# Transformer layer with three gated attention branches and top-4 mixture of experts

A Trainium2 kernel in raw Bass, and a series of changes to it. Each change is traced through the code, then its result is given.

The kernel runs as separate instruction streams for SP, GpSimd, PE, Activation and Vector, ordered against one another by semaphores. SP streams weight chunks into the ring slots of one SBUF arena; during the front phase six of these slots serve the projections while the other attention buffers lie further up in the arena. For each of twelve attention units PE writes scores to PSUM banks 2 and 3, Vector moves them to SBUF, adding a bias for the units of kind A and B, and takes row maxima, Activation exponentiates with row sums, and PE turns the probabilities into banks 6 and 7, from which they are copied into `pT`, and multiplies them by the values. The inverse row sums enter through `scaled_ident`, the right operand of the turning products. After the merge, output projection and routing, the 32 experts run in a loop of gathered gate/up and down products, and a runtime loop handles overflow blocks.

## The inputs

The reference program's inputs, by name, type and shape:

~~~text
x: float32 [1, 256, 1024]
mem: float32 [1, 256, 1024]
attn_norm_g: float32 [1, 1024]
mem_norm_g: float32 [1, 1024]
w_in: float32 [1, 1024, 7424]
w_mem_kv: float32 [1, 1024, 1024]
na_rpb: float32 [1, 8, 15, 31]
t5_rel_bias: float32 [32, 12]
w_branch_a: float32 [1, 512, 1024]
w_branch_b: float32 [1, 256, 1024]
w_branch_c: float32 [1, 512, 1024]
w_out: float32 [1, 1024, 1024]
ffn_norm_g: float32 [1, 1024]
router_w: float32 [1, 1024, 32]
router_b: float32 [1, 32]
expert_w_gate_up: float32 [1, 32, 1024, 2048]
expert_b_gate_up: float32 [1, 32, 2048]
expert_w_down: float32 [1, 32, 1024, 1024]
expert_b_down: float32 [1, 32, 1024]
final_norm_g: float32 [1024]
~~~

## The kernel

This version passes the check below. Parts that the changes do not touch are left out, as marked.

~~~python
import math
from contextlib import ExitStack
import numpy as np
import concourse.bass as bass
from concourse import mybir
F32 = mybir.dt.float32
F32R = mybir.dt.float32r
I32 = mybir.dt.int32
ALU = mybir.AluOpType
ACT = mybir.ActivationFunctionType
AX_X = mybir.AxisListType.X
P = 128
D = 1024
KC = D // P
S = 256
T = S // P
MEM = 256
GRID_W, WIN_COLS, WIN_ROWS = 64, 16, 8
NA_HEADS, HD = 8, 64
DIL = (1, 4, 16)
DIL_WINDOW = (128, 512, 2048)
GROUP_HEADS = 4
DIL_HEADS = GROUP_HEADS * len(DIL)
MEM_HEADS, MEM_HD = 4, 128
T5_BUCKETS, T5_MAX_DIST = 32, 1024
EXPERTS, TOP_K = 32, 4
ALPHA, LIMIT, EPS = 1.702, 7.0, 1e-6
NEG = -1e30
SENTINEL = -3e38
REPLACED = -3.2e38
NO_SLOT = 4096.0
BLK = 64
CHUNK = 2048
RING = 20
FRONT_RING = 6
SPLIT_SLOT = 6
SCORE_SLOT = 8
SECOND_SPLIT_SLOT = 10
FRONT_SLOT = 12
FRONT_WORK = 22784
LATE_PARTS = (39, 41)
IMAGES = 3
EXPERT_CHUNKS = 12
MAX_OVERFLOW = S * TOP_K // BLK
REL = 2 * S
IMG = 2 * P + 2
SLOTS_W = 256
FRONT = ([("mem", i) for i in range(4)] + [("in", i) for i in (15, 16)] + [("in", i) for i in range(15)]
# ... lines 49 to 52 left out
NF = len(FRONT)
OUT0 = NF - 4
LAST_A, ONLY_B = FRONT.index(("branch_a", 1)), FRONT.index(("branch_b", 0))
WIDE = (("mem", 2), ("in", 4), ("in", 12), ("in", 17), ("in", 19), ("in", 25))
WIDE_FIRST = [i for i, chunk in enumerate(FRONT) if chunk in WIDE]
WIDE_LAST = [i + 1 for i in WIDE_FIRST]
assert all(FRONT[i + 1] == (FRONT[i][0], FRONT[i][1] + 1) for i in WIDE_FIRST)
PLAIN = [sum(not kind.startswith("branch") for kind, _ in FRONT[:i]) for i in range(NF + 1)]
MERGE_BANK = (6, 7, 2, 3)
UNITS = [("C", 0, 0), ("C", 1, 0)] + [("A", j, 0) for j in range(4)] + [("B", j, g) for j in range(2) for g in range(3)]
NU = len(UNITS)
OUTPUT_OF = [0, 1, 2, 3, 4, 5, 6, 6, 6, 7, 7, 7]
LAST_OF_B = (8, 11)
SCALE_AT = {2: 0, 3: 1, 4: 2, 5: 3, 6: 4, 7: 5, 8: 6, 11: 7}
TURN_LAG, PV_LAG = 3, 4
WARM = 18
STEP_AFTER = {6: 0, 7: 1, 10: 2, 11: 3, 12: 4, 13: 5, 18: 6, 19: 7, 20: 8, 22: 9, 23: 10, 24: 11, 27: 12, 28: 13, 29: 14,
              30: 15}
T5_STORE_AFTER = 11
STEP_SLOT = {s: i for i, s in STEP_AFTER.items()}
DOWN_BIAS_AT = {9: (0, 0), 10: (0, 1), 11: (1, 0), 12: (1, 1)}
IMAGE_AFTER = {u: 9 if u < 2 + IMAGES else STEP_SLOT[u - IMAGES] + FRONT_RING for u in range(2, NU)}
EARLY_AFTER = {36: 0, 38: 4, 39: 6, 40: 8, 41: 10}
FIRST_LAP = {2: 38, 12: 38, 14: 40, 18: 41, 16: NF}
FIRST_LONG = 4
LENT_TO = 5
LENT = (EXPERT_CHUNKS * LENT_TO + 2, EXPERT_CHUNKS * LENT_TO + 3)
QK_DONE, QKV_DONE = {"C": 6, "A": 10, "B": 18}, {"C": 6, "A": 12, "B": 21}
QKT = {0: 0, 1: 2, 2: 4, 3: 6, 6: 8, 7: 10, 8: 12, 9: 14, 10: 16, 11: 18, 15: 20, 16: 22}
V_COL = {4: 0, 5: 256, 12: 512, 13: 768, 14: 1024}
Q_SCALE = {0: HD ** -0.5, 1: HD ** -0.5, 6: HD ** -0.5, 7: HD ** -0.5, 8: HD ** -0.5,
           15: MEM_HD ** -0.5, 16: MEM_HD ** -0.5}
GATE_BRANCH = {**{i: (1, i - 17) for i in range(17, 21)}, **{i: (0, i - 25) for i in range(25, 29)},
               **{i: (1, i - 21) for i in range(21, 25)}}
def own_parity(u):
    kind, _, g = UNITS[u]
    return kind == "B" and g > 0
def image_rows(u):
    kind, j, g = UNITS[u]
    return 2 * j if kind == "A" else NA_HEADS + g * GROUP_HEADS + 2 * j
def unit_blocks(u):
    kind, j, g = UNITS[u]
    if kind == "A":
        return j, 4 + j, 128 * j
    b = g * 2 + j
    return 8 + b, 14 + b, 512 + 128 * b
PART_PAIRS = ((0, 0), (1, 0), (0, 1))
def output_blocks(o):
    kind, j, _ = UNITS[last_unit_of(o)]
    return {"C": (20 + 2 * j, 2), "A": (j, 1), "B": (16 + j, 1)}[kind]
def gate_up_chunk(n):
    return EXPERT_CHUNKS * n - 4 if n else 0
def down_chunk(n):
    return gate_up_chunk(n + 1) + KC if n + 1 < EXPERTS else EXPERT_CHUNKS * EXPERTS - 4
def transfers():
    short, long, down = [(j, 2) for j in range(0, KC, 2)], [(0, 4), (4, 4)], [(KC, 2), (KC + 2, 2)]
    end_down = [(KC, 2), (KC + 2, 1), (KC + 3, 1)]
    order = [(0, *t) for t in short]
    for n in range(1, EXPERTS):
        lent = [(0, 4), (4, 2), (6, 1), (7, 1)]
        order += [(n, *t) for t in (lent if n == LENT_TO else long if FIRST_LONG <= n < EXPERTS - 1 else short)]
        order += [(n - 1, *t) for t in (down if n < EXPERTS - 1 else end_down)]
    order += [(EXPERTS - 1, *t) for t in end_down]
    c, out = 0, {}
    for e, j, m in order:
        out[c] = (e, j, m)
        c += m
    return out
TRANSFERS = transfers()
def last_unit_of(o):
    return max(u for u in range(NU) if OUTPUT_OF[u] == o)
def build(nc, t):
# ... lines 125 to 132 left out
    t5_scratch = nc.dram_tensor("t5_scratch", [DIL_HEADS, REL], F32, kind="Internal").ap()
    with ExitStack() as ctx:
        def sb(name, shape, dt=F32):
            return ctx.enter_context(nc.sbuf_tensor(name, shape, dt))
        def sem(name):
            return ctx.enter_context(nc.semaphore(name))
# ... lines 139 to 148 left out
        earlier, ones = until_ranked[:, 256:256 + P], until_ranked[:, 256 + P:512]
        rb = sb("router_b_sb", [P, EXPERTS])
        stack4 = sb("stack4", [P, EXPERTS])
        pick_raw = sb("pick_raw", [P, 2, EXPERTS + 1])
        sumsq = sb("sumsq", [P, 4, T])
        rstd = sb("rstd", [P, 4, T])
        row_max = sb("row_max", [P, NU, 4])
        neg_max = sb("neg_max", [P, 8, 4])
        exp_sum = sb("exp_sum", [P, NU, 4])
        inv_sum = sb("inv_sum", [P, 8, 4])
        ovf = sb("ovf", [P, MAX_OVERFLOW + 1], I32)
        b_tmp = sb("b_tmp", [P, 2, 4])
        base = -(-nc.sbuf_base // 64) * 64
        FRONT0, MOE0 = FRONT_SLOT * CHUNK, RING * CHUNK
        arena = nc.alloc_sbuf_tensor_at("arena", [P, FRONT0 + FRONT_WORK], F32, offset=base)
        ring = arena[:, 0:RING * CHUNK].rearrange("p (r c) -> p r c", r=RING)
        def split_at(name, at, *dims):
            return nc.alloc_sbuf_tensor_at(name, [P, *dims], F32R, offset=base + 4 * at)
        def area(off, *dims):
            n = int(np.prod(dims))
            assert off + n <= FRONT0 + FRONT_WORK
            flat = arena[:, off:off + n]
            if len(dims) == 2:
                return flat.rearrange("p (a b) -> p a b", a=dims[0])
            if len(dims) == 3:
                return flat.rearrange("p (a b c) -> p a b c", a=dims[0], b=dims[1])
            if len(dims) == 4:
                return flat.rearrange("p (a b c d) -> p a b c d", a=dims[0], b=dims[1], c=dims[2])
            return flat
        pT = area(FRONT0, 2, 2, 2, S)
        image = area(FRONT0 + 2048, IMAGES, 2, IMG)
        na_mask = area(FRONT0 + 2048 + IMAGES * 2 * IMG, 4, GRID_W // 2)
        v = area(FRONT0 + 4352, T, 1280)
        mv = area(FRONT0 + 6912, T, MEM_HEADS * MEM_HD)
        qkT = area(FRONT0 + 8192, 24, S)
        mkT = area(FRONT0 + 14336, MEM_HEADS, MEM)
        scaled_ident = area(FRONT0 + 15360, 2, 4, P)
        gates = area(FRONT0 + 16384, T, D)
        onehot = area(FRONT0 + 4352, REL)[0:T5_BUCKETS + 3, :]
        t5_in = area(FRONT0 + 4864, DIL_HEADS)[0:T5_BUCKETS + 3, :]
        mem_raw = area(FRONT0, T, D)
        mem_n = area(FRONT0 + 16384, T, D)
        t5_rows = area(FRONT0 + 16384, REL)[0:DIL_HEADS, :]
# ... lines 192 to 198 left out
        def parts_at(i):
            return late_parts[:] if i in LATE_PARTS else w_parts[i % 2][:]
        def gate_cols(buf, lo, width):
            if buf:
                return gates[:, :, lo:lo + width]
            half = v[:, :, 0:512] if lo >= 512 else mv
            return half[:, :, lo % 512:lo % 512 + width]
        XT = nc.alloc_sbuf_tensor_at("gathered_T", [P, 2, KC, 2 * BLK], F32, offset=h_at)
        bias_raw = nc.alloc_sbuf_tensor_at("bias_raw", [P, 2, 512], F32, offset=h_at + 4 * 2 * KC * 2 * BLK)
        bias_parts = nc.alloc_sbuf_tensor_at("bias_parts", [P, 2, 512], F32R, offset=h_at + 4 * (2 * KC * 2 * BLK + 2 * 512))
        place = [MOE0]
        def moe(*dims):
            at = place[0]
            place[0] += int(np.prod(dims))
            return area(at, *dims)
# ... lines 214 to 216 left out
        WT = moe(2, S)
        ends_le = area(place[0], MAX_OVERFLOW, EXPERTS)
        gate_c, up_c = moe(512), moe(512)
        iota, part_sums = moe(BLK), moe(T, 4)
        assert place[0] <= FRONT0 + 18688
        router_parts = area(place[0], S)
        sig = moe(512)
        y_sb, aT = moe(512), moe(4, P)
        wT_sel = moe(S)[0:EXPERTS, :]
        pick = split_at("pick", place[0], 2, 2 * BLK)
        moe(2 * 2 * BLK)
        until_routed = area(place[0], 512)
        logits, top8, replaced = moe(T, 40), moe(T, 8), moe(T, 40)
        mask, neg_top = moe(T, EXPERTS), moe(T)
        prob, prob_m, w_sum, w_inv = moe(T, EXPERTS), moe(T, EXPERTS), moe(T), moe(T)
        tmp_a, tmp_b, count = moe(T, EXPERTS), moe(T, EXPERTS), moe(EXPERTS)
        w_sel, keys = moe(T, EXPERTS), moe(T, EXPERTS + 4)
        okeys = moe(T, EXPERTS)
        extra, ends = moe(EXPERTS), moe(EXPERTS)
        ovf_f = moe(MAX_OVERFLOW)
        final_g, far_iota, b_dn = x[:, 0, :], x[:, 1, :], x[0:EXPERTS, 1, :]
        final = xn[:]
        ps = ctx.enter_context(nc.psum_tensor("ps", [P, 8, 512], F32))
        landed = [sem(f"landed{i}") for i in range(RING)]
        lent_in = {c: sem(f"lent_in{c}") for c in LENT}
        sums_open = sem("sums_open")
        first_in, t5_in_done, consts_in = sem("first_in"), sem("t5_in_done"), sem("consts_in")
# ... lines 244 to 261 left out
        h_high, h_low = sem("h_high"), sem("h_low")
        sums_ready = sem("sums_ready")
        sq_done, std_ready = sem("sq_done"), sem("std_ready")
        probs_exp = sem("probs_exp")
        front_evac, wide_done = sem("front_evac"), sem("wide_done")
        scores_ready, scores_drained = sem("scores_ready"), sem("scores_drained")
        max_ready, exp_done, scale_ready = sem("max_ready"), sem("exp_done"), sem("scale_ready")
        probs_turned, pT_dve, pT_act = sem("probs_turned"), sem("pT_dve"), sem("pT_act")
        pv_done, out_high, out_low = sem("pv_done"), sem("out_high"), sem("out_low")
        merged_ready = sem("merged_ready")
        router_ps, top_ready = sem("router_ps"), sem("top_ready")
        mask_ready, rank_ps, wsel_ready = sem("mask_ready"), sem("rank_ps"), sem("wsel_ready")
        wT_ps, wT_ok = sem("wT_ps"), sem("wT_ok")
# ... lines 275 to 285 left out
        def front_landed(eng, i):
            eng.wait_ge(landed[i % FRONT_RING], 16 * (i // FRONT_RING + 1))
        def ring_slot(c):
            return (c + SCORE_SLOT) % RING
        def front_fills(r):
            return len(range(r, NF, FRONT_RING)) if r < FRONT_RING else 0
        x_flat = x[:].rearrange("p t c -> p (t c)")
        bias_flat = bias_raw[:].rearrange("p b c -> p (b c)")
        lent_pieces = {LENT[0]: [bias_flat[:, 0:512], bias_flat[:, 512:1024], until_ranked[:], until_routed],
                       LENT[1]: [x_flat[:, 512 * i:512 * (i + 1)] for i in range(4)]}
        def piece(c, i):
            return lent_pieces[c][i] if c in LENT else ring[:, ring_slot(c), 512 * i:512 * (i + 1)]
        def fills_through(c):
            return front_fills(ring_slot(c)) + sum(ring_slot(b) == ring_slot(c) for b in TRANSFERS if b <= c and b not in LENT)
        ALL_CHUNKS = EXPERTS * EXPERT_CHUNKS
        def overflow_fills(j):
            return front_fills(ring_slot(j)) + sum(ring_slot(c) == ring_slot(j) for c in TRANSFERS if c not in LENT) + 1
        def by_row(dst, tt):
            return dst[:, tt, :].rearrange("p (a q) -> p a q", a=KC)
        def rows_of(src, tt):
            return src[:, tt, :].rearrange("p (q a) -> p a q", a=KC)
        def bcast(ap, axis, n):
            dims = [list(d) for d in ap.ap]
            return bass.AP(ap.tensor, ap.offset, dims[:axis] + [[0, n]] + dims[axis:])
        def reversed_tiles(ap):
            dims = [list(d) for d in ap.ap]
            step, n = dims[-1]
            return bass.AP(ap.tensor, ap.offset + (P - 1) * step, dims[:-1] + [[P * step, n // P], [-step, P]])
# ... lines 314 to 322 left out
        def _(sp):
            def load_weights(e, j, m, r):
                if j < KC:
                    src = w_gu[bass.ds(e, 1), :, j * CHUNK:(j + m) * CHUNK].rearrange("o p c -> (o p) c")
                else:
                    first = (j - KC) % 2 * CHUNK
                    src = w_dn[bass.ds(e, 1), :, (j - KC) // 2, first:first + m * CHUNK].rearrange("o p c -> (o p) c")
                sp.dma_start(ring[:, r:r + m, :].rearrange("p r c -> p (r c)"), src).then_inc(landed[r], 16)
            for tt in range(T):
                sp.dma_start(mem_raw[:, tt, :], t["mem"].rearrange("b (t p) d -> (b p) t d", p=P)[:, tt, :]).then_inc(mem_in[tt], 16)
            sp.dma_start(ident[:], t["ident"]).then_inc(first_in, 16)
            sp.dma_start(g_rows[:], t["g_rows"]).then_inc(first_in, 16)
            for i in range(NF):
# ... lines 336 to 356 left out
                if i == 0:
                    sp.dma_start(dst[:, 0:KC // 2], src[:, 0:KC // 2]).then_inc(first_half_in, 16)
                    dst, src = dst[:, KC // 2:], src[:, KC // 2:]
                sp.dma_start(dst, src).then_inc(landed[i % FRONT_RING], 16)
                if i in EARLY_AFTER:
                    if i == 36:
                        sp.wait_ge(pv_done, NU)
                    if i == 38:
                        sp.wait_ge(branch_evac, 4)
# ... lines 366 to 369 left out
                if i == FRONT_RING - 1:
                    sp.dma_start(na_mask[:], t["na_mask"]).then_inc(consts_in, 16)
                    sp.dma_start(earlier, t["earlier"]).then_inc(consts_in, 16)
                    sp.dma_start(stack4[:], t["stack4"]).then_inc(consts_in, 16)
                    sp.dma_start(pick_raw[:], t["pick"]).then_inc(consts_in, 16)
                    sp.dma_start(rw, t["router_w"].rearrange("l (k p) e -> (l p) k e", p=P)).then_inc(consts_in, 16)
                    sp.dma_start(rb[:], bass.AP(t["router_b"].tensor, 0, [[0, P], [1, EXPERTS]])).then_inc(consts_in, 16)
                if i == T5_STORE_AFTER:
                    sp.wait_ge(t5_copied, 1)
# ... lines 379 to 389 left out
            def load_bias():
                for part in range(2):
                    for h in range(2):
                        row = EXPERTS * (2 * part + h)
                        sp.dma_start(bias_raw[row:row + EXPERTS], b_gu[0].rearrange("e (b h c) -> h e b c", b=2, h=2)[h]
                                     ).then_inc(bias_in, 16)
            sp.wait_ge(merged_ready, 4)
            sp.dma_start(iota, bass.AP(t["iota"].tensor, 0, [[0, P], [1, BLK]])).then_inc(iota_in, 16)
            for c, used in FIRST_LAP.items():
                sp.wait_ge(chunk_used, used)
                if used == NF:
                    load_bias()
                load_weights(*TRANSFERS[c], ring_slot(c))
            def lend(c, first, n, place):
                e, j, _ = TRANSFERS[c]
                src = w_gu[bass.ds(e, 1), :, j * CHUNK + 512 * first:j * CHUNK + 512 * (first + n)].rearrange("o p c -> (o p) c")
                sp.dma_start(place, src).then_inc(lent_in[c], 16)
            sp.wait_ge(normed, 3)
            sp.wait_ge(tile_normed, 1)
            sp.wait_ge(sums_open, 1)
            lend(LENT[1], 0, 4, x_flat)
            lend(LENT[0], 2, 1, until_ranked[:])
            sp.wait_ge(bias_ready, 1)
            lend(LENT[0], 0, 2, bias_flat)
            for c, (_, _, m) in TRANSFERS.items():
# ... lines 415 to 421 left out
                if c == gate_up_chunk(LENT_TO + 2):
                    assert c - RING + m > LENT[1]
                    sp.dma_start(b_dn, t["expert_b_down"].rearrange("l e c -> (l e) c")).then_inc(b_dn_in, 16)
                    sp.dma_start(final_g, bass.AP(t["final_norm_g"].tensor, 0, [[0, P], [1, D]])).then_inc(final_g_in, 16)
            sp.wait_ge(routed, 1)
            n_over = sp.value_load(ovf[0:1, MAX_OVERFLOW:MAX_OVERFLOW + 1], min_val=0, max_val=MAX_OVERFLOW)
            with sp.If(0 < n_over):
                sp.dma_start(far_iota, bass.AP(t["iota"].tensor, 0, [[0, P], [1, D]])).then_inc(iota_in, 16)
                with sp.Fori(0, MAX_OVERFLOW) as b:
                    with sp.If(b < n_over):
                        e_b = sp.value_load(ovf[0:1, bass.ds(b, 1)], min_val=0, max_val=EXPERTS - 1)
                        sp.wait_ge(chunk_used, b * EXPERT_CHUNKS + (NF + ALL_CHUNKS))
                        for j in range(0, EXPERT_CHUNKS, 2):
                            load_weights(e_b, j, 2, ring_slot(j))
# ... lines 436 to 453 left out
        def _(pe):
            def mm(out, lhsT, rhs, start, stop, **kw):
                return nc.tensor.matmul(out, lhsT, rhs, start=start, stop=stop, **kw)
            def turn(src, m, first_bank):
# ... lines 458 to 467 left out
            pe.wait_ge(first_in, 32)
            nc.tensor.transpose(ps[:, 6, 0:4 * KC], g_rows[:], ident[0:4 * KC, 0:4 * KC]).then_inc(gcols_ps, 1)
            turn(mem_n, 0, 0)
            def head_scores(u):
# ... lines 472 to 486 left out
                            if own_parity(u):
                                last = mm(out[:, 0:P], qkT[rows, qb, of_tile], qkT[rows, kb, of_tile], True, True)
                            else:
                                last = mm(out, qkT[rows, qb, of_tile], qkT[rows, kb, :], True, True)
                last.then_inc(scores_ready, 1)
            def turn_probs(u):
                o = OUTPUT_OF[u]
                pe.wait_ge(scale_ready, o + 1)
                if u == 0:
                    pe.wait_ge(t5_copied, 1)
                else:
                    pe.wait_ge(pT_dve, u)
                    pe.wait_ge(pT_act, u)
                for hh in range(2):
                    if own_parity(u):
                        for tt in range(T):
                            last = mm(ps[:, 6 + hh, tt * P:(tt + 1) * P], scores[:, u % 4, hh, tt, 0:P],
                                      scaled_ident[:, o % 2, 2 * hh + tt, :], True, True)
                        continue
                    for kt in range(T):
                        for tt in range(T):
                            last = mm(ps[:, 6 + hh, kt * S + tt * P:kt * S + (tt + 1) * P],
                                      scores[:, u % 4, hh, tt, kt * P:(kt + 1) * P], scaled_ident[:, o % 2, 2 * hh + tt, :],
                                      True, True)
                last.then_inc(probs_turned, 1)
            def attend(u):
                kind, j, g = UNITS[u]
                o = OUTPUT_OF[u]
                pe.wait_ge(pT_dve, u + 1)
                pe.wait_ge(pT_act, u + 1)
                pe.wait_ge(front_evac, QKV_DONE[kind])
                if o >= 2:
                    pe.wait_ge(out_low, o - 1)
                for kt in range(T):
                    for hh in range(2):
                        rhs = pT[:, u % 2, hh, kt, :]
                        if kind == "C":
                            continue
                        _, _, vc = unit_blocks(u)
                        if kind == "B":
                            for qt in range(T):
                                of_tile = slice(qt * P, (qt + 1) * P)
                                if own_parity(u) and qt != kt:
                                    continue
                                turned_probs = pT[:, u % 2, hh, 0 if own_parity(u) else kt, of_tile]
                                last = mm(ps[64 * hh:64 * hh + 64, 4 + o % 2, of_tile], v[:, kt, vc + 64 * hh:vc + 64 * hh + 64],
                                          turned_probs, (kt, qt, g) == (0, 0, 0), g == 2, skip_group_check=True)
                            continue
                        last = mm(ps[64 * hh:64 * hh + 64, 4 + o % 2, 0:S], v[:, kt, vc + 64 * hh:vc + 64 * hh + 64], rhs,
                                  kt == 0 and g == 0, kt == T - 1 and (kind == "A" or g == 2))
                if kind == "C":
                    for hh in range(2):
                        for kt in range(T):
                            h = 2 * j + hh
                            last = mm(ps[:, 4 + o % 2, hh * S:(hh + 1) * S], mv[:, kt, h * P:(h + 1) * P],
                                      pT[:, u % 2, hh, kt, :], kt == 0, kt == T - 1)
                last.then_inc(pv_done, 1)
            def turn_x1(s):
                pe.wait_ge(front_evac, PLAIN[OUT0 + s + 1])
                for k in range(2):
                    for tt in range(T):
                        last = nc.tensor.transpose(ps[:, 2 + s, k * S + tt * P:k * S + (tt + 1) * P],
                                                   x[:, tt, (2 * s + k) * P:(2 * s + k + 1) * P], ident[:])
                last.then_inc(x1_turned, 1)
            def router_part(s):
                pe.wait_ge(x1T_dve if s % 2 else x1T_act, s // 2 + 1)
                for k in range(2):
                    last = mm(ps[32 * s:32 * s + EXPERTS, 6, 0:S], rw[:, 2 * s + k, :], x1T[:, 2 * s + k, :], k == 0, k == 1)
                return last
            def parts_of_chunk(i, a, k, kc):
                if a == 0 and k % (kc // 2) == 0:
                    pe.wait_ge(high_ready, 2 * i + 1 + k // (kc // 2))
                if a == 2 and k == 0:
                    pe.wait_ge(low_ready, i + 1)
# ... lines 561 to 676 left out
            def open_with_x(tt, hn):
                return mm(ps[:, 4 + 2 * tt + hn, :], ident[:], x[:, tt, 512 * hn:512 * (hn + 1)], True, False, skip_group_check=True)
            def open_half_with_x(half):
                cols = slice(256 * half, 256 * half + 256)
                mm(ps[:, 7, cols], ident[:], x[:, 1, 512 + 256 * half:768 + 256 * half], half == 0, False, skip_group_check=True)
# ... lines 682 to 697 left out
            def gather_half(half, width, bank=3):
                for k in range(4):
                    for tt in range(T):
                        last = mm(ps[:, bank, k * P:k * P + width], xn[:, tt, (4 * half + k) * P:(4 * half + k + 1) * P],
                                  P_pair[:, tt, 0:width], tt == 0, tt == T - 1)
                last.then_inc(gathered, 1)
# ... lines 704 to 712 left out
            def bias_rows(pick_slot, first=True):
                for b in range(2):
                    mm(ps[:, b, :], pick[:, pick_slot, :], bias_parts[:, b, :], first, False, skip_group_check=True)
            def gate_up(weights, k, xt, first=False):
                for b in range(2):
                    for h in range(2):
# ... lines 719 to 722 left out
            def turn_weights():
                for tt in range(T):
                    last = nc.tensor.transpose(ps[:, 3, tt * P:(tt + 1) * P], PW[:, tt, :], ident[:])
                last.then_inc(WT_ps, 1)
            def turn_act():
                for f in range(4):
                    last = nc.tensor.transpose(ps[:, 2, f * P:(f + 1) * P], sig.rearrange("p (q f) -> p f q", f=4)[:, f, :], ident[:])
                last.then_inc(aT_ps, 1)
            def down(slot, j, bank):
                for kk in range(2):
                    k = 2 * (j - KC) + kk
# ... lines 734 to 742 left out
            def add_down_bias(tt, hn):
                pe.wait_ge(b_dn_in, 16)
                mm(ps[:, 4 + 2 * tt + hn, :], wT_sel[:, tt * P:(tt + 1) * P], b_dn[:, 512 * hn:512 * (hn + 1)],
                   False, False, skip_group_check=True)
            pe.wait_ge(P_ready, 1)
            pe.wait_ge(normed, 3)
            pe.wait_ge(tile_normed, 1)
            gather_half(0, 2 * BLK)
            gather_half(1, 2 * BLK, 2)
            def weights_landed(c):
                if c in LENT:
                    pe.wait_ge(lent_in[c], {LENT[0]: 48, LENT[1]: 16}[c])
                else:
                    pe.wait_ge(landed[ring_slot(c)], 16 * fills_through(c))
            def down_products(n, bank):
                pe.wait_ge(aT_ready, n + 1)
                for j in range(KC, EXPERT_CHUNKS):
                    c = down_chunk(n) + j - KC
                    if c in TRANSFERS:
                        weights_landed(c)
                    down(ring_slot(c), j, bank)
# ... lines 764 to 810 left out
            def close_second_last():
                pe.wait_ge(y_ready, EXPERTS - 1)
                scatter((EXPERTS - 2) % 2)
                pe.wait_ge(PW_ready, EXPERTS)
                turn_weights()
# ... lines 816 to 854 left out
        def _(act):
            def square_sums(src, junk, m, arrive=None):
# ... lines 857 to 862 left out
                nc.scalar.activation(rstd[:, m, :], sumsq[:, m, :], ACT.Sqrt, scale=1.0 / D, bias=eps[:, 0:1]
                                     ).then_inc(std_ready, 1)
            def high_of_turned(parts, turn_no, gain, banks, first=0):
                for q, bank in enumerate(banks, first):
                    act.wait_ge(turned, 4 * turn_no + q + 1)
# ... lines 868 to 874 left out
            def high_part(i):
                front_landed(act, i)
                if i >= 2:
                    act.wait_ge(chunk_used, i - 1)
                for h in range(2):
                    half = slice(h * CHUNK // 2, (h + 1) * CHUNK // 2)
                    nc.scalar.copy(parts_at(i)[:, 0, half], ring[:, i % FRONT_RING, half]).then_inc(high_ready, 1)
# ... lines 882 to 890 left out
            def exps(u):
                kind, j, g = UNITS[u]
                o = OUTPUT_OF[u]
                act.wait_ge(max_ready, o + 1)
                for hh in range(2):
                    for tt in range(T):
                        p = scores[:, u % 4, hh, tt, 0:P if own_parity(u) else S]
                        last = nc.scalar.activation(p, p, ACT.Exp, bias=neg_max[:, o, 2 * hh + tt:2 * hh + tt + 1],
                                                    accum_out=exp_sum[:, u, 2 * hh + tt:2 * hh + tt + 1])
                last.then_inc(exp_done, 1)
            def move_wide(i, tt):
                kind, n = FRONT[i - 1]
                src = ps[:, (PLAIN[i - 1] + tt) % 2, :]
                if kind == "mem":
                    e = nc.scalar.copy(mv[:, tt, :], src)
                elif n in V_COL:
                    e = nc.scalar.copy(v[:, tt, V_COL[n]:V_COL[n] + 512], src)
                else:
                    buf, c = GATE_BRANCH[n]
                    act.wait_ge(t5_saved, 16)
                    e = nc.scalar.activation(gate_cols(buf, c * 256, 512)[:, tt, :], src, ACT.Sigmoid)
                e.then_inc(front_evac, 1)
            for i, (kind, n) in enumerate(FRONT):
                if i == 1:
                    high_of_turned(hHL, 1, 1, range(4, 8))
                if i in WIDE_LAST:
                    act.wait_ge(wide_done, WIDE_LAST.index(i) + 1)
                    move_wide(i, 0)
                merging = ONLY_B < i < OUT0
                if i + 2 < NF and not merging:
                    high_part(i + 2)
                if i - 1 in STEP_AFTER and STEP_AFTER[i - 1] in LAST_OF_B:
                    exps(STEP_AFTER[i - 1])
                if i in WIDE_LAST:
                    act.wait_ge(chunk_used, i + 1)
                    move_wide(i, 1)
# ... lines 927 to 991 left out
            act.wait_ge(rstd_ready, 1)
            nc.scalar.mul(by_row(xn, 1), rows_of(x, 1), rstd[:, 2, 1:2]).then_inc(tile_normed, 1)
            act.wait_ge(top_ready, 1)
            for tt in range(T):
# ... lines 996 to 998 left out
            nc.scalar.copy(bias_parts[:], bias_raw[:]).then_inc(bias_high, 1)
            def move_gathered(half, xt, width, count_before, bank=3):
                act.wait_ge(gathered, count_before + 1)
                for k in range(4):
                    c = 4 * half + k
                    last = nc.scalar.mul(xt[:, c, 0:width], ps[:, bank, k * P:k * P + width],
                                         g_cols[:, 3 * KC + c:3 * KC + c + 1])
                last.then_inc(XT_ready, 1)
            for half in range(2):
                move_gathered(half, XT[:, 0], 2 * BLK, half, 3 - half)
            def move_weights(n, wt_slot):
                act.wait_ge(WT_ps, n + 2)
                nc.scalar.copy(WT[:, wt_slot, :], ps[:, 3, 0:S]).then_inc(WT_ready, 1)
            def sigmoid(n):
                act.wait_ge(gate_ready, n + 1)
                nc.scalar.activation(sig, gate_c, ACT.Sigmoid, scale=ALPHA).then_inc(sig_ready, 1)
            def move_down(chunks, bank):
                act.wait_ge(chunk_used, chunks + NF)
                nc.scalar.copy(y_sb, ps[:, bank, :]).then_inc(y_ready, 1)
            for n in range(EXPERTS):
                if n:
                    move_weights(n - 1, (n - 1) % 2)
                if n + 2 < EXPERTS:
                    move_gathered(n % 2, XT[:, (n // 2 + 1) % 2], 2 * BLK, n + 2)
                sigmoid(n)
                if n:
                    move_down(down_chunk(n - 1) + 4, 3)
            move_weights(EXPERTS - 1, (EXPERTS - 1) % 2)
            n_over = act.value_load(ovf[0:1, MAX_OVERFLOW:MAX_OVERFLOW + 1], min_val=0, max_val=MAX_OVERFLOW)
            with act.If(0 < n_over):
                with act.Fori(0, MAX_OVERFLOW) as b:
                    with act.If(b < n_over):
                        for half in range(2):
                            move_gathered(half, XT[:, 0], BLK, b * 2 + (EXPERTS + half))
                        move_weights(b + EXPERTS, 1)
                        sigmoid(b + EXPERTS)
                        move_down(b * EXPERT_CHUNKS + (ALL_CHUNKS + EXPERT_CHUNKS), 3)
            nc.scalar.activation(b_tmp[:, 0, 0:1], eps[:], ACT.Sqrt)
            for tt in range(T):
                for h in range(2):
                    cols = slice(512 * h, 512 * h + 512)
                    act.wait_ge(sums_done, 2 * tt + h + 1)
                    last = nc.scalar.activation(final[:, tt, cols], ps[:, 4 + 2 * tt + h, :], ACT.Square,
# ... lines 1042 to 1048 left out
        def _(dve):
            vec = nc.vector
            links = [0]
            def link(i):
                links[0] += 1
                i.then_inc(dve_chain, 1)
                dve.wait_ge(dve_chain, links[0])
            def normalise(src, dst, m):
                dve.wait_ge(std_ready, m + 1)
                link(vec.reciprocal(rstd[:, m, :], rstd[:, m, :]))
                for tt in range(T):
                    last = vec.tensor_scalar(dst[:, tt, :], src[:, tt, :], rstd[:, m, tt:tt + 1], None, ALU.mult)
                last.then_inc(normed, 1)
            def low_of_turned(parts, turn_no, gain, banks, first=0):
                for q, bank in enumerate(banks, first):
                    dve.wait_ge(h_high, 4 * turn_no + q + 1)
# ... lines 1065 to 1074 left out
            def merge(y, gate_buf, lo, width, add):
                m, g = xn[:, :, lo:lo + width], gate_cols(gate_buf, lo, width)
                if not add:
                    return vec.tensor_tensor(m, g, y, ALU.mult)
                link(vec.tensor_tensor(g, g, y, ALU.mult))
                return vec.tensor_tensor(m, m, g, ALU.add)
# ... lines 1081 to 1098 left out
            for i, (kind, n) in enumerate(FRONT):
# ... lines 1100 to 1114 left out
                if kind == "out":
# ... lines 1116 to 1125 left out
                    if n == 3:
                        dve.wait_ge(square_parts, 4)
                        vec.tensor_reduce(sumsq[:, 2, :], part_sums, AX_X, ALU.add).then_inc(sums_ready, 1)
                if i in STEP_AFTER:
                    s = STEP_AFTER[i]
                    if s < NU:
                        kind_u, j, g = UNITS[s]
                        dve.wait_ge(scores_ready, s + 1)
                        if s >= 4:
                            dve.wait_ge(probs_turned, s - 3)
                        if kind_u != "C":
                            b = (s - 2) % IMAGES
                            dve.wait_ge(image_in[b], 16 * ((s - 2) // IMAGES + 1))
                        for tt in range(T):
                            src = ps[:, 2:4, tt * S:(tt + 1) * S]
                            dst = scores[:, s % 4, :, tt, :]
                            if kind_u == "C":
                                last = vec.tensor_copy(dst, src)
                            elif own_parity(s):
                                rel = image[:, b, :, 0:S + 2].rearrange("p h (j e) -> p h j e", e=2)[:, :, 0:P, 1]
                                last = vec.tensor_tensor(dst[:, :, 0:P], src[:, :, 0:P], rel, ALU.add)
                            else:
                                rel = image[:, b, :, 1 - tt:1 - tt + S].rearrange("p h (j e) -> p h e j", e=2)
                                by_parity = "p h (e j) -> p h e j"
                                last = vec.tensor_tensor(dst.rearrange(by_parity, e=2), src.rearrange(by_parity, e=2), rel, ALU.add)
                        last.then_inc(scores_drained, 1)
                        dve.wait_ge(scores_drained, s + 1)
                        if kind_u == "A":
                            dve.wait_ge(consts_in, 96)
                            for hh in range(2):
                                masked = scores[:, s % 4, hh].rearrange("p t (e r c) -> p (t e) r c", e=2, c=GRID_W // 2)
                                link(vec.tensor_tensor(masked, masked, bcast(na_mask[:], 2, 4), ALU.add))
                        width = P if own_parity(s) else S
                        link(vec.tensor_reduce(row_max[:, s, :], scores[:, s % 4].rearrange("p h t k -> p (h t) k")[:, :, 0:width],
                                               AX_X, ALU.max))
                        o = OUTPUT_OF[s]
                        if s == last_unit_of(o):
                            top = row_max[:, s, :]
                            if kind_u == "B":
                                top = b_tmp[:, 0, :]
                                link(vec.tensor_reduce(top, row_max[:, s - 2:s + 1, :].rearrange("p u c -> p c u"), AX_X, ALU.max))
                            vec.tensor_scalar(neg_max[:, o, :], top, -1.0, None, ALU.mult).then_inc(max_ready, 1)
                    u = s - TURN_LAG
                    if 0 <= u < NU:
                        dve.wait_ge(probs_turned, u + 1)
                        if u >= 2:
                            dve.wait_ge(pv_done, u - 1)
                        k = 1 if own_parity(u) else T
                        vec.tensor_copy(pT[:, u % 2, 0, 0:k], ps[:, 6, 0:k * S].rearrange("p (k q) -> p k q", k=k)).then_inc(pT_dve, 1)
                    if s in SCALE_AT:
                        o = SCALE_AT[s]
                        w = last_unit_of(o)
                        dve.wait_ge(exp_done, w + 1)
                        total = exp_sum[:, w, :]
                        if UNITS[w][0] == "B":
                            total = b_tmp[:, 1, :]
                            link(vec.tensor_reduce(total, exp_sum[:, w - 2:w + 1, :].rearrange("p u c -> p c u"), AX_X, ALU.add))
                        link(vec.reciprocal(inv_sum[:, o, :], total))
                        if o >= 2:
                            dve.wait_ge(probs_turned, last_unit_of(o - 2) + 1)
                        for c in range(4):
                            last = vec.tensor_scalar(scaled_ident[:, o % 2, c, :], ident[:], inv_sum[:, o, c:c + 1], None, ALU.mult)
                        last.then_inc(scale_ready, 1)
                    u = s - PV_LAG
                    if 0 <= u < NU and u == last_unit_of(OUTPUT_OF[u]):
                        dve.wait_ge(out_high, OUTPUT_OF[u] + 1)
                        high, low, src = output_parts(OUTPUT_OF[u])
                        vec.tensor_tensor(low, src, high.bitcast(F32), ALU.subtract).then_inc(out_low, 1)
            link(vec.memset(logits[:, :, EXPERTS:], SENTINEL))
            link(vec.memset(keys[:, :, EXPERTS:], -NO_SLOT))
            vec.memset(b_tmp[:], 0.0).then_inc(gu_drained, 1)
            dve.wait_ge(std_ready, 3)
            vec.reciprocal(rstd[:, 2, :], rstd[:, 2, :]).then_inc(rstd_ready, 1)
            dve.wait_ge(parts_ps, 1)
            vec.tensor_copy(router_parts, ps[:, 6, 0:S]).then_inc(parts_in, 1)
# ... lines 1201 to 1205 left out
            for tt in range(T):
                link(vec.max(top8[:, tt, :], logits[:, tt, :]))
            vec.tensor_scalar(neg_top, top8[:, :, 0], -1.0, None, ALU.mult).then_inc(top_ready, 1)
            link(vec.memset(top8[:, :, TOP_K:], SENTINEL))
            for tt in range(T):
# ... lines 1211 to 1216 left out
            link(vec.reciprocal(w_inv, w_sum))
            vec.tensor_tensor(w_sel, prob_m, bcast(w_inv, 2, EXPERTS), ALU.mult).then_inc(wsel_ready, 1)
            dve.wait_ge(rank_ps, 1)
            link(vec.tensor_scalar(tmp_a, mask, NO_SLOT, -NO_SLOT, ALU.mult, ALU.add))
            link(vec.tensor_tensor(keys[:, :, 0:EXPERTS], tmp_a, ps[:, 0, 0:T * EXPERTS].rearrange("p (t e) -> p t e", t=T),
                                   ALU.add))
            def gather_matrix(col, width, slots):
                for tt in range(T):
                    last = vec.tensor_scalar(P_pair[:, tt, col:col + width], slots, keys_at[0][:, tt, keys_at[1]], None,
                                             ALU.is_equal)
                return last
# ... lines 1228 to 1255 left out
            def pick_rows(pick_slot, e):
                vec.tensor_copy(pick[:, pick_slot, :].rearrange("p (h s) -> p h s", h=2),
                                bcast(pick_raw[:, :, e].rearrange("p h o -> p (h o)"), 2, BLK)).then_inc(pick_ready, 1)
# ... lines 1259 to 1303 left out
            def first_half_mean(tt):
                dve.wait_ge(half_squares, 2 * tt + 1)
                vec.tensor_scalar(sumsq[:, 3, tt:tt + 1], part_sums[:, tt, 0:1], 1.0 / D, EPS, ALU.mult, ALU.add
                                  ).then_inc(half_mean, 1)
# ... lines 1308 to 1316 left out
def t5_bucket(rel):
    half = T5_BUCKETS // 2
    exact = half // 2
    n = np.abs(rel)
    large = exact + (np.log(np.maximum(n, 1).astype(np.float32) / exact) / math.log(T5_MAX_DIST / exact)
                     * (half - exact)).astype(np.int32)
    return np.where(rel > 0, half, 0) + np.where(n < exact, n, np.minimum(large, half - 1))
def constants():
# ... lines 1325 to 1342 left out
    return {"pick": pick.reshape(P, 2, EXPERTS + 1), "bucket_onehot": onehot, "group_of_head": group, "na_mask": na_mask, "ident": np.eye(P, dtype=np.float32),
            "stack4": np.tile(np.eye(EXPERTS, dtype=np.float32), (4, 1)),
            "earlier": np.triu(np.ones((P, P), np.float32), 1), "iota": np.arange(D, dtype=np.float32)}
_DIRECT = ["x", "mem", "w_in", "w_mem_kv", "t5_rel_bias", "w_branch_a", "w_branch_b", "w_branch_c", "w_out", "router_w",
           "router_b", "expert_w_gate_up", "expert_b_gate_up", "expert_w_down", "expert_b_down", "final_norm_g"]
def kernel(**inputs):
# ... lines 1349 to 1362 left out
    t = {n: nc.dram_tensor(f"in_{n}", a.shape, mybir.dt.from_np(a.dtype), kind="ExternalInput").ap()
         for n, a in arrays.items()}
    t["out"] = nc.dram_tensor("out_0", (1, S, D), F32, kind="ExternalOutput").ap()
# ... lines 1366 to 1369 left out
~~~

## The check

Each version is built for the chip and then run in the instruction-level simulator with its race detector on. The run must end, and the outputs must be finite and agree with the reference within bounds. A version can fail by a data race (a PSUM bank conflict among them), a semaphore race, a deadlock, NaN or inf, wrong values, a read of memory that it has not written, or a refusal by the build. The simulator fills memory that was never written with NaN and refuses most reads of bytes that still belong to an earlier tile.

## Change 1, to the kernel above

This one passes the check and is taken as given; a later change starts from it.

~~~diff
--- before.py
+++ after.py
@@ -1012,8 +1012,10 @@
             def sigmoid(n):
                 act.wait_ge(gate_ready, n + 1)
                 nc.scalar.activation(sig, gate_c, ACT.Sigmoid, scale=ALPHA).then_inc(sig_ready, 1)
-            def move_down(chunks, bank):
+            def move_down(chunks, bank, n):
                 act.wait_ge(chunk_used, chunks + NF)
+                act.wait_ge(prod_ready, n + 1)
+                act.wait_ge(sig_ready, n + 1)
                 nc.scalar.copy(y_sb, ps[:, bank, :]).then_inc(y_ready, 1)
             for n in range(EXPERTS):
                 if n:
@@ -1022,7 +1024,7 @@
                     move_gathered(n % 2, XT[:, (n // 2 + 1) % 2], 2 * BLK, n + 2)
                 sigmoid(n)
                 if n:
-                    move_down(down_chunk(n - 1) + 4, 3)
+                    move_down(down_chunk(n - 1) + 4, 3, n)
             move_weights(EXPERTS - 1, (EXPERTS - 1) % 2)
             n_over = act.value_load(ovf[0:1, MAX_OVERFLOW:MAX_OVERFLOW + 1], min_val=0, max_val=MAX_OVERFLOW)
             with act.If(0 < n_over):
@@ -1032,7 +1034,7 @@
                             move_gathered(half, XT[:, 0], BLK, b * 2 + (EXPERTS + half))
                         move_weights(b + EXPERTS, 1)
                         sigmoid(b + EXPERTS)
-                        move_down(b * EXPERT_CHUNKS + (ALL_CHUNKS + EXPERT_CHUNKS), 3)
+                        move_down(b * EXPERT_CHUNKS + (ALL_CHUNKS + EXPERT_CHUNKS), 3, b + EXPERTS)
             nc.scalar.activation(b_tmp[:, 0, 0:1], eps[:], ACT.Sqrt)
             for tt in range(T):
                 for h in range(2):
~~~

## Change 2, to the kernel above

~~~diff
--- before.py
+++ after.py
@@ -500,8 +500,7 @@
                 for hh in range(2):
                     if own_parity(u):
                         for tt in range(T):
-                            last = mm(ps[:, 6 + hh, tt * P:(tt + 1) * P], scores[:, u % 4, hh, tt, 0:P],
-                                      scaled_ident[:, o % 2, 2 * hh + tt, :], True, True)
+                            last = nc.tensor.transpose(ps[:, 6 + hh, tt * P:(tt + 1) * P], scores[:, u % 4, hh, tt, 0:P], ident[:])
                         continue
                     for kt in range(T):
                         for tt in range(T):
~~~

The change makes `turn_probs` turn the own-parity units with a plain transpose against `ident` in place of a product with `scaled_ident`. Two things are to be checked: whether the own-parity probabilities that `attend` reads from `pT` still carry the factor `inv_sum`, and whether the transposes leave each block in banks 6 and 7 where the copies into `pT` read it.

`scaled_ident[:, o % 2, c, :]` is `ident[:]` times `inv_sum[:, o, c:c + 1]`, so the removed product gave transposed scores with each query column multiplied by its inverse sum. `own_parity` holds for kind "B" with `g > 0`, which is units 7, 8, 10 and 11. For them the transpose against `ident[:]` yields the bare exponentials from `exps`, and `vec.tensor_copy(pT[:, u % 2, 0, 0:k], ...)` moves bank 6 without a factor. These probabilities are not normalised.

The destination `ps[:, 6 + hh, tt * P:(tt + 1) * P]` is unchanged. Two fp32 blocks fill columns 0 to 255, which the copy reads with `k` equal to 1, so the placement holds.

`attend` accumulates units 6, 7 and 8 into one bank, and units 9, 10 and 11 into another. Units 6 and 9 still use `scaled_ident`. A row's total over its three units includes exp(0) = 1 at the maximum and exceeds 1 with any further weight. Terms too large by that total are added to normalised ones, which no later common factor can separate, so the output is wrong.

Verdict: it gives wrong values.

Result: the version gave wrong values.

~~~text
output 0 (1, 256, 1024): relative error 3.437e-01 (under 2e-2 is asked for); farthest at (0, 116, 198): -18.39236068725586 for -2.3569955825805664
~~~

## Change 3, on top of change 1

~~~diff
--- before.py
+++ after.py
@@ -1015,7 +1015,6 @@
             def move_down(chunks, bank, n):
                 act.wait_ge(chunk_used, chunks + NF)
                 act.wait_ge(prod_ready, n + 1)
-                act.wait_ge(sig_ready, n + 1)
                 nc.scalar.copy(y_sb, ps[:, bank, :]).then_inc(y_ready, 1)
             for n in range(EXPERTS):
                 if n:
~~~

The change removes the wait on `sig_ready` from `move_down`, leaving the waits on `chunk_used` and `prod_ready` before the copy into `y_sb`. Two things are to be checked: whether `prod_ready` reaches `n + 1` only after `sigmoid(n)` has completed, and whether every order that the copy needs against accesses of `sig`, `gate_c` and `y_sb` is given by the remaining waits.

`sigmoid(n)` reads `gate_c` and writes `sig`; the copy reads `ps[:, bank, :]` and writes `y_sb`. `moe` hands out consecutive views: `gate_c` and `up_c` of 512 floats each, `iota` of 64, `part_sums` of 8, `sig` of 512, then `y_sb`. So `y_sb` starts 512 floats after `sig` and 1608 after `gate_c`. The copy shares no byte with `sigmoid(n)`, and it needs no finished sigmoid, whatever `prod_ready` implies about one.

What the copy does need is order on bank 3 and on `y_sb`. `act.wait_ge(chunk_used, chunks + NF)` stays; for n = 1 it asks for `NF + 20`, past chunks 16 to 19, which `down_products(0, ...)` takes. The kernel above, given as passing, holds the same copy behind this wait alone, with the same buffers. The kept `prod_ready` wait only adds order to that.

No increment is removed. The version it starts from completes with all of these waits and one more, so taking that one away cannot close a circle of waits.

Verdict: it passes the check.

Result: the version passed the check.

## Change 4, to the kernel above

~~~diff
--- before.py
+++ after.py
@@ -178,6 +178,9 @@
         pT = area(FRONT0, 2, 2, 2, S)
         image = area(FRONT0 + 2048, IMAGES, 2, IMG)
         na_mask = area(FRONT0 + 2048 + IMAGES * 2 * IMG, 4, GRID_W // 2)
+        stats_at = FRONT0 + 4096
+        row_max, exp_sum = area(stats_at, NU, 4), area(stats_at + 64, NU, 4)
+        neg_max, inv_sum = area(stats_at + 128, 8, 4), area(stats_at + 192, 8, 4)
         v = area(FRONT0 + 4352, T, 1280)
         mv = area(FRONT0 + 6912, T, MEM_HEADS * MEM_HD)
         qkT = area(FRONT0 + 8192, 24, S)
~~~

The change rebinds `row_max`, `exp_sum`, `neg_max` and `inv_sum` to arena views from `FRONT0 + 4096`, leaving their earlier allocations in place. Two things are to be checked: whether the four views are disjoint from each other and from every arena view live with them, and whether the weight load into the ring slot covering them starts only after their last access.

Counted from `FRONT0`, `pT` ends at 2048, `image` takes 3 * 2 * 258 = 1548 floats to 3596, `na_mask` takes 128 to 3724, and `v` and `onehot` begin at 4352. The new views start at 4096: `row_max` and `exp_sum` take 48 floats at +0 and +64, `neg_max` and `inv_sum` take 32 at +128 and +192. They end at 4320, apart from one another and inside the gap, with the shapes they had.

`FRONT0 + 4096` is 14 * 2048, the start of ring slot 14. `EARLY_AFTER` pairs 39 with transfer 6, and `ring_slot(6)` is 14. SP has passed `sp.wait_ge(pv_done, NU)` at 36 by then.

The twelfth `pv_done` comes from `attend(11)`, which needs `pT_dve` 12, hence `probs_turned` 12, hence `scale_ready` 8. That increment sits on the last multiply reading `inv_sum`. Vector first waits for `exp_done` 12, which ends all uses of `neg_max` and all writes of `exp_sum` by `exps` and follows `max_ready` 8, issued after the last `row_max` read. Vector's last read of `exp_sum` comes before the reciprocal into `inv_sum`, and so before that multiply. The weights therefore land after every access.

Verdict: it passes the check.

Result: the version passed the check.
